# A change to a kernel

A Trainium2 kernel in raw Bass. Each change is traced through the code before it is run; then its result is given, and at the end why.

## The inputs

From the reference program:

~~~python
D_MODEL = 1024
BATCH = 1
SEQ = 256
DEPTH = 2
HGRN_HEADS = 4
HGRN_HEAD_DIM = 128
HGRN_WIDTH = HGRN_HEADS * HGRN_HEAD_DIM
HGRN_CHUNK = 64
SB_HEADS = 8
SB_HEAD_DIM = 64
SB_WIDTH = SB_HEADS * SB_HEAD_DIM
SB_BLOCK = 128
FFN_DIM = 3584
N_EXPERTS = 8
TOP_K = 2
RMS_EPS = 1e-6
IN_WIDTH = 4 * HGRN_WIDTH + 3 * SB_WIDTH + 2 * D_MODEL
GRID_W = 64
CTX_LEN = 256
HEAD_DIM = 64
MIX_WIDTH = D_MODEL
GROUP_WIDTH = MIX_WIDTH // 2
N_Q_HEADS = GROUP_WIDTH // HEAD_DIM
N_KV_HEADS = N_Q_HEADS // 4
KV_WIDTH = N_KV_HEADS * HEAD_DIM
HYENA_WIDTH = GROUP_WIDTH
HYENA_ORDER = 2
HYENA_SHORT_CONV = 3
HYENA_EMB = 33
HYENA_HIDDEN = 64
HYENA_DECAY_TARGET = 1e-2
HYENA_SHORT_DECAY_PCT = 0.3
HYENA_LONG_DECAY_PCT = 1.5
Q_BLOCK = 128
WINDOW = 128
NA_ROWS = 8
NA_COLS = 16
ROPE_THETA = 10000.0
EPS = 1e-6
NEG_INF = -1e30
N_EVEN = (DEPTH + 1) // 2
N_ODD = DEPTH // 2
EVEN_SPLITS = (GROUP_WIDTH, KV_WIDTH, KV_WIDTH, (HYENA_ORDER + 1) * HYENA_WIDTH, GROUP_WIDTH, HYENA_WIDTH)
def setup_inputs(seed=0):
    out = dict(first_inputs(seed))
    for name, value in second_inputs(seed + 1).items():
        if name != "x":
            out[name + "_2"] = value
    return out
def setup_inputs(seed=0):
    import zlib
    import numpy as np
    out = dict(_drawn_inputs(seed))
    spreads = {}
    factors = {'hgrn_lb_logits': 2.962,
     'hgrn_out_norm': 2.982,
     'glob_q_norm_2': 8.0,
     'glob_k_norm_2': 8.0,
     'hy_conv_b_2': 2.693,
     'win_q_norm_2': 8.0,
     'win_k_norm_2': 8.0,
     'win_sink_2': 8.0,
     'nat_q_norm_2': 8.0,
     'nat_k_norm_2': 8.0,
     'nat_rpb_2': 38.292}
    for name, (base, spread) in spreads.items():
        noise = np.random.default_rng([zlib.crc32(name.encode()), seed]).standard_normal(out[name].shape)
        drawn = base * np.exp(spread * noise) if base else spread * noise
        out[name] = jnp.asarray(drawn.astype(out[name].dtype))
    for name, factor in factors.items():
        out[name] = (out[name] * factor).astype(out[name].dtype)
    return out
~~~

## The kernel

This version passes the check below. Parts that the changes do not touch are left out, as marked.

~~~python
from contextlib import ExitStack
import numpy as np
import concourse.bass as bass
from concourse import mybir
F32 = mybir.dt.float32
F32R = mybir.dt.float32r
BF16 = mybir.dt.bfloat16
I32 = mybir.dt.int32
ACT = mybir.ActivationFunctionType
ALU = mybir.AluOpType
AX = mybir.AxisListType
P = 128
D = 1024
KD = D // P
S = 256
F = 3584
E = 8
PW = 2048
RING = 6
# ... lines 20 to 23 left out
IN1 = 22
IN2 = 13
ADA = 12
OUTP = 4
FSTEP = F // 256
FFN = 3 * FSTEP
# ... lines 30 to 33 left out
HQ, HF, HOG, SQ, SK, GA, GB = 0, 4, 8, 12, 16, 20, 28
# ... lines 35 to 42 left out
S_MIX, S_FFN, S_FIN, S_NG, S_ON, S_LB, S_QK, S_CW, S_CB, S_SINK, S_ADA, S_ROUT, S_COND, S_HYP = np.cumsum(
# ... lines 44 to 92 left out
def two_blocks(nc, panels, x_in, ctx_in, consts_in, small_in, dft_in, decay_in, pos_in, w1_in, w2_in, w3_in,
               skip_in, rpb_in, out):
    stack = ExitStack()
    with stack:
        def sb(name, words, parts=P, dt=F32):
            return stack.enter_context(nc.sbuf_tensor(name, [parts, words], dt))
        sems = {}
        def sem(name):
            if name not in sems:
                sems[name] = stack.enter_context(nc.semaphore(name))
            return sems[name]
        seen = {}
        def nth(eng, name, k=1):
            key = (eng.engine, name)
# ... lines 107 to 112 stand in the diff
        hT = sb("hT", KD * 512)
        at_proj = nc.sbuf_base
        proj = sb("proj", 26 * 512)
        at_yT = nc.sbuf_base
        yT = sb("yT", KD * 512)
        at_arena = nc.sbuf_base
# ... lines 119 to 126 left out
        stat = sb("stat", 16)
        rt = sb("rt", 400)
# ... lines 129 to 135 stand in the diff
        h_low = over("h_low", at_yT, KD * S, KD * S)
        xe_high = over("xe_high", at_hT, 0, KD * P)
# ... lines 138 to 143 stand in the diff
        c3 = cT[:, :].rearrange("p (k n) -> p k n", k=KD)
        ones1 = cst[:, K_ONE:K_ONE + 1]
        eps1 = cst[:, K_EPS:K_EPS + 1]
        def K(at, n=P):
            return cst[:, at:at + n]
        def bank(b, n=1):
            return ps[:, b:b + n, :].rearrange("p b n -> p (b n)")
        def slot(p, a, b):
            s = p % RING
            return ring[:, s * PW + a:s * PW + b]
# ... lines 154 to 158 left out
        def attention_units(layer):
            us = []
            def gqa(c, half, qt, stream, kind):
                r = slice(half * 64, half * 64 + 64)
                first = 0 if stream == 0 else 2
                us.append(dict(
# ... lines 165 to 167 left out
                    v=lambda n: proj[:, C_V * 512 + (first + n) * P + half * 64:][:, 0:64],
# ... lines 169 to 212 left out
        LANDED = [sem(f"panel_landed_{s}") for s in range(RING)]
        DONE = sem("panels_multiplied")
        def split(t, p, a, b):
            s = p % SPLIT
            return t[:, s * PW + a:s * PW + b]
        @block.sync
        def _(sp):
            def load(p, s):
                sp.dma_start(ring[:, s * PW:(s + 1) * PW], panels[bass.ds(p, 1), :, :].rearrange("a p n -> p (a n)")) \
                  .then_inc(LANDED[s], 16)
# ... lines 223 to 225 left out
            for s in range(RING):
                load(s, s)
            sp.dma_start(cT[:, :], ctx_in).then_inc(sem("context_landed"), 16)
            full = PANELS // RING
            with sp.Fori(1, full) as r:
                for s in range(RING):
                    sp.wait_ge(DONE, r * RING + (s - RING + 1))
                    load(r * RING + s, s)
            for p in range(full * RING, PANELS):
                sp.wait_ge(DONE, p - RING + 1)
                load(p, p % RING)
        @block.tensor
        def _(pe):
            at = [0]
            def mm(o, w, m, start, stop, skip=False):
                return nc.tensor.matmul(o, w, m, start=start, stop=stop, skip_group_check=skip)
            def landed(p, rounds=0):
                pe.wait_ge(LANDED[p % RING], 16 * (p // RING + 1) + rounds * 16)
            def take():
                p = at[0]
                at[0] += 1
                landed(p)
                return p
            def panel_T(p, b, n, rhs):
                for m in range(2):
                    o = bank(b)[:, m * 256:m * 256 + n] if n <= 256 else bank(b + m)
                    for k in range(KD):
                        last = mm(o, slot(p, k * 256 + m * P, k * 256 + (m + 1) * P), rhs(k), k == 0, k == KD - 1)
                return last
            def norm(streams=1):
                pe.wait_ge(sem("squares_ready"), nth(pe, "squares_ready"))
                for s in range(streams):
                    for k in range(KD):
# ... lines 259 to 278 stand in the diff
            def hgrn():
# ... lines 280 to 317 left out
            def stick():
                pe.wait_ge(sem("hgrn_done"), nth(pe, "hgrn_done"))
                for g in range(2):
# ... lines 321 to 325 left out
                    for i in range(4):
# ... lines 327 to 329 left out
                        qh = proj[r, (SQ + h // 2) * S:(SQ + h // 2 + 1) * S]
# ... lines 331 to 341 left out
                    for i in range(4):
# ... lines 343 to 346 left out
                        mm(o, v(0), w[:, 0:S], True, False)
# ... lines 348 to 367 stand in the diff
                    for j in range(2):
                        landed(p + j, r)
                        panel_T(p + j, 2 * j + f % 2, S, lambda k: h3[:, k, 0:S]).then_inc(DONE, 1)
                def down(p, f, r, count):
                    landed(p, r)
                    pe.wait_ge(sem("hidden_ready"), count)
                    for k in range(2):
                        for m in range(KD):
                            last = mm(bank(4 + m // 2)[:, (m % 2) * S:(m % 2 + 1) * S],
                                      slot(p, k * D + m * P, k * D + (m + 1) * P),
                                      hb[f % 2][:, k * S:(k + 1) * S], False, True, True)
                    last.then_inc(DONE, 1)
                er = e * (FFN // RING)
# ... lines 381 to 388 left out
                    down(p0 + 7, 1, er + i, e * FSTEP + i * 2 + 2)
# ... lines 390 to 399 stand in the diff
                def up(p, b, count):
                    pe.wait_ge(sem("panel_split"), count)
                    for m in range(2):
                        for k in range(KD):
                            last = mm3(bank(b)[:, m * S:(m + 1) * S], W(p, k * 256 + m * P, k * 256 + (m + 1) * P),
                                       (h_high[:, k * S:(k + 1) * S], h_low[:, k * S:(k + 1) * S]),
                                       k == 0, k == KD - 1)
                    last.then_inc(DONE, 1)
                def down(p, f, count, hidden):
                    pe.wait_ge(sem("panel_split"), count)
                    pe.wait_ge(sem("hidden_split"), hidden)
                    for k in range(2):
                        a = (f % 2) * 512 + k * S
                        for m in range(KD):
                            last = mm3(bank(4 + m // 2)[:, (m % 2) * S:(m % 2 + 1) * S],
                                       W(p, k * D + m * P, k * D + (m + 1) * P),
                                       (hid_high[:, a:a + S], hid_low[:, a:a + S]), False, True, True)
                    last.then_inc(DONE, 1)
# ... lines 418 to 431 left out
                up(p0 + 39, 3, 40)
# ... lines 433 to 439 stand in the diff
                                  sml[:, S_ROUT + k * 8:S_ROUT + k * 8 + 8], k == 0, k == KD - 1)
                last.then_inc(sem("logits_ready"), 1)
                for j in range(4):
# ... lines 443 to 445 left out
                    for c in range(4):
                        last = nc.tensor.transpose(bank(j)[:, c * P:(c + 1) * P],
                                                   h3[:, half * 4 + c, tb * P:(tb + 1) * P], K(K_ID))
# ... lines 449 to 477 left out
            def compact_expert(p0, e):
# ... lines 479 to 481 left out
                def up(p, b, count):
                    pe.wait_ge(sem("panel_split"), count)
                    for k in range(KD):
                        last = mm3(bank(b)[:, 0:S], (xe_high[:, k * P:(k + 1) * P], xe_low[:, k * P:(k + 1) * P]),
                                   W(p, k * 256, (k + 1) * 256), k == 0, k == KD - 1)
                    last.then_inc(DONE, 1)
# ... lines 488 to 493 left out
                def down(p, f, count, hidden):
                    pe.wait_ge(sem("panel_split"), count)
                    pe.wait_ge(sem("hidden_split"), hidden)
                    for k in range(2):
                        a = (f % 2) * 512 + k * P
                        for n in range(2):
                            last = mm3(bank(4 + n), (hid_high[:, a:a + P], hid_low[:, a:a + P]),
                                       W(p, k * D + n * 512, k * D + (n + 1) * 512), False, True, True)
                    last.then_inc(DONE, 1)
# ... lines 503 to 535 left out
            for layer in range(2):
                norm()
                project1()
                hgrn()
                stick()
# ... lines 541 to 547 stand in the diff
                else:
                    router()
                    many = pe.value_load(crowded[0:1, 0:1], min_val=0, max_val=1)
                    with pe.If(many == 1):
                        with pe.Fori(0, E) as e:
                            ffn(at[0], e)
                    with pe.Else():
                        with pe.Fori(0, E) as e:
                            compact_expert(at[0], e)
                        pe.wait_ge(sem("rows_copied"), E + 1)
                        scatter(E, 4 * E)
                    at[0] += E * FFN
            norm()
# ... lines 561 to 591 left out
            def adaln():
                if at[0] == BLOCK1:
# ... lines 594 to 596 left out
                for p in range(ADA):
                    q = take()
                    for k in range(KD):
                        last = mm(bank(1 + p // 2)[0:2, (p % 2) * 256:(p % 2 + 1) * 256], cond[:, 2 * k:2 * k + 2],
                                  slot(q, k * 256, (k + 1) * 256), k == 0, k == KD - 1)
                    last.then_inc(DONE, 1)
# ... lines 603 to 607 left out
            def project2(layer):
                pe.wait_ge(sem("h_mod_ready"), nth(pe, "h_mod_ready", 2 * KD))
                for p in range(IN2):
                    q = take()
# ... lines 612 to 633 left out
                    last.then_inc(DONE, 1)
# ... lines 635 to 733 left out
            def out2(layer):
                n = 512 if layer == 0 else S
                pe.wait_ge(sem("y2_ready"), nth(pe, "y2_ready"))
                for j in range(OUTP):
                    q = take()
                    for m in range(2):
                        for k in range(KD):
                            last = mm(bank(2 * j + m)[:, 0:n], slot(q, k * 256 + m * P, k * 256 + (m + 1) * P),
                                      y3[:, k, 0:n], k == 0, k == KD - 1)
                    last.then_inc(DONE, 1)
            pv_count = [0]
            hyena_filters()
            for layer in range(2):
                adaln()
                norm(2)
# ... lines 749 to 755 left out
        def _(act):
            chain = [0]
            def step(ins):
                chain[0] += 1
                ins.then_inc(sem("scalar_steps"), 1)
                act.wait_ge(sem("scalar_steps"), chain[0])
            def f(o, i, fn, **kw):
                return nc.scalar.activation(o, i, fn, **kw)
            panel = [0]
# ... lines 765 to 771 stand in the diff
                    act.wait_ge(sem("x_done"), nth(act, "x_done"))
                if streams == 2:
                    act.wait_ge(sem("context_landed"), 16)
                    step(f(h3[:, :, 0:S], x3, ACT.Square))
# ... lines 776 to 791 stand in the diff
                E = [e0, arena[:, 4096:5120]]
                act.wait_ge(sem("proj_even_copied"), 11 * (layer + 1))
                act.wait_ge(sem("proj_odd_copied"), 11 * (layer + 1))
# ... lines 795 to 811 left out
                for lv in range(8):
# ... lines 813 to 815 left out
                    f(v[:, :, 0, :], v[:, :, 0, :], ACT.Exp, scale=-1.0).then_inc(sem("level_decay_ready"), 1)
                act.wait_ge(sem("level_scores_ready"), nth(act, "level_scores_ready", 9))
                f(arena[:, 8192:8704], bank(4), ACT.Copy).then_inc(sem("cross_copied"), 1)
                act.wait_ge(sem("hgrn_o_ready"), nth(act, "hgrn_o_ready"))
                f(e0, bank(5, 2), ACT.Square).then_inc(sem("hgrn_o_squared"), 1)
                act.wait_ge(sem("hgrn_mean_square_ready"), nth(act, "hgrn_mean_square_ready"))
# ... lines 822 to 827 stand in the diff
                    act.wait_ge(sem("stick_z_ready"), nth(act, "stick_z_ready"))
                    step(f(L.rearrange("p (h t) -> p h t", h=4), ps[:, 0:4, 0:384], ACT.Abs))
                    step(f(L, L, ACT.Exp, scale=-1.0))
# ... lines 831 to 842 stand in the diff
                    act.wait_ge(DONE, more + (p + 1))
# ... lines 844 to 849 left out
            def high_part(p, before, rounds):
                act.wait_ge(LANDED[p % RING], rounds * 16 + 16 * (p // RING + 1))
                act.wait_ge(DONE, before + (p - 2))
                f(split(W_high, p, 0, PW), ring[:, (p % RING) * PW:(p % RING + 1) * PW], ACT.Copy) \
                    .then_inc(sem("panel_high"), 1)
            def silu_and_high(p0, e, before, n, src, made):
                sg = [arena[:, 0:n], arena[:, 512:512 + n]]
                eF, eR = e * FFN, e * (FFN // RING)
                def silu(p, f_, more):
                    act.wait_ge(DONE, more + (p + 1))
                    f(sg[f_ % 2], bank(f_ % 2)[:, 0:n], ACT.Silu).then_inc(sem("gate_activated"), 1)
                def hidden(f_, count):
                    act.wait_ge(sem(made), count)
                    a = (f_ % 2) * 512
                    f(hid_high[:, a:a + n], src(f_), ACT.Copy).then_inc(sem("hidden_high"), 1)
                silu(p0, 0, eF)
                for p in range(2, 5):
                    high_part(p0 + p, eF, eR)
                with act.Fori(0, FSTEP // 2 - 1) as i:
                    for j in range(1, 3):
                        silu(p0 + 3 * j - 1, j, eF + i * 6)
                        hidden(j - 1, before + i * 2 + j)
                        for p in range(3 * j + 2, 3 * j + 5):
                            high_part(p0 + p, eF + i * 6, eR + i)
                silu(p0 + 38, 1, eF)
                hidden(0, before + (FSTEP - 1))
# ... lines 876 to 884 stand in the diff
                silu_and_high(p0, 0, 0, 512, lambda f_: hb[f_ % 2], "hidden_made")
            def compact_expert(p0, e):
                high_part(p0, e * FFN, e * (FFN // RING))
                act.wait_ge(sem("tokens_gathered"), e + 1)
                f(xe_high[:, :], bank(2, 2), ACT.Copy).then_inc(sem("tokens_high"), 1)
                high_part(p0 + 1, e * FFN, e * (FFN // RING))
                silu_and_high(p0, e, e * FSTEP, 256, lambda f_: bank(6)[:, 0:S], "hidden_turned")
# ... lines 892 to 903 stand in the diff
                else:
                    act.wait_ge(sem("router_max_ready"), nth(act, "router_max_ready"))
                    for tb in range(2):
                        ins = f(rt[:, 16 + 8 * tb:24 + 8 * tb], rt[:, 8 * tb:8 * tb + 8], ACT.Exp,
                                bias=rt[:, 34 + tb:35 + tb])
                        if tb == 0:
                            step(ins)
                    ins.then_inc(sem("router_exp_ready"), 1)
                    act.wait_ge(sem("h_turned"), nth(act, "h_turned"))
                    f(hN, bank(0, 4), ACT.Copy).then_inc(sem("h_tokens_copied"), 1)
                    act.wait_ge(sem("slot_weights_ready"), nth(act, "slot_weights_ready"))
                    f(G[:, S:], bank(4, 4), ACT.Copy).then_inc(sem("slot_weights_copied"), 1)
                    act.wait_ge(sem("crowded_ready"), nth(act, "crowded_ready"))
                    many = act.value_load(crowded[0:1, 0:1], min_val=0, max_val=1)
                    with act.If(many == 1):
                        with act.Fori(0, E) as e:
                            ffn(panel[0], e)
                    with act.Else():
                        with act.Fori(0, E) as e:
                            compact_expert(panel[0], e)
                    panel[0] += E * FFN
            norm()
# ... lines 926 to 946 left out
            def project2(layer):
                for p in range(IN2):
                    multiplied(1)
# ... lines 950 to 956 left out
                    f(o, i, ACT.Copy).then_inc(sem("pair_copied"), 1)
# ... lines 958 to 976 left out
            def hyena():
                nat = proj[:, (C_HU + 4) * 512:(C_HU + 12) * 512]
                for j in range(8):
                    act.wait_ge(sem("natural_ready"), nth(act, "natural_ready"))
                    f(nat[:, j * 512:(j + 1) * 512], bank(j % 2), ACT.Copy).then_inc(sem("natural_copied"), 1)
            def attend(layer):
                us = attention_units(layer)
                n = len(us)
                def turned_copy(j):
# ... lines 986 to 989 left out
                    f(probsT(j)[:, 0:kk], bank(2 + j % 2)[:, 0:kk], ACT.Copy).then_inc(sem("probsT_ready"), 1)
# ... lines 991 to 1021 left out
            for layer in range(2):
                panel[0] += ADA
# ... lines 1024 to 1031 left out
                act.wait_ge(DONE, panel[0])
                f(arena[0:2, 6144:9216], ps[0:2, 1:7, :].rearrange("p b n -> p (b n)"), ACT.Copy) \
                    .then_inc(sem("ada_rows_copied"), 1)
                norm(streams=2)
# ... lines 1036 to 1040 left out
                panel[0] += OUTP
# ... lines 1042 to 1045 left out
        def _(pool):
# ... lines 1047 to 1060 left out
            for o in range(2):
# ... lines 1062 to 1068 left out
                pool.tensor_tensor(hm, a[:, :, 0, :], a[:, :, 1, :], ALU.subtract).then_inc(sem("taps_combined"), 1)
        @block.vector
        def _(dve):
            chain = [0]
            def step(ins):
                chain[0] += 1
                ins.then_inc(sem("vector_steps"), 1)
                dve.wait_ge(sem("vector_steps"), chain[0])
            V = nc.vector
            panel = [0]
            def multiplied(k):
                panel[0] += k
                dve.wait_ge(DONE, panel[0])
            def signal(ins, name):
                ins.then_inc(sem(name), 1)
                made[name] = made.get(name, 0) + 1
                dve.wait_ge(sem(name), made[name])
            made = {}
# ... lines 1087 to 1093 stand in the diff
                    o = h3[:, k, 0:S] if out3 is None else out3[:, k, :]
                    ins = V.scalar_tensor_tensor(o, x3[:, k, :], sml[:, col + k:col + k + 1], rstd[:, 0:S],
                                                 ALU.mult, ALU.mult)
                    if out3 is None:
                        signal(ins, name)
                    elif k < KD - 1:
# ... lines 1100 to 1111 stand in the diff
                E = [e0, lf]
                sc, cross = arena[:, 7168:8192], arena[:, 8192:8704]
                z = proj[:, HF * S:(HF + 4) * S]
                heads = lambda a: a.rearrange("p (h t) -> p h t", h=4)
                dve.wait_ge(sem("proj_even_copied"), 11 * (layer + 1))
                dve.wait_ge(sem("proj_odd_copied"), 11 * (layer + 1))
                if layer == 1:
                    step(V.tensor_tensor(lbs[:, 0:4], sml[:, S_LB + 4:S_LB + 8], sml[:, S_LB:S_LB + 4], ALU.subtract))
# ... lines 1120 to 1123 left out
                step(V.scalar_tensor_tensor(lf, z, 0.0, e0, ALU.min, ALU.subtract))
                if layer == 0:
                    signal(V.tensor_tensor(e0, lf, z, ALU.subtract), "key_exponent_ready")
                else:
                    step(V.scalar_tensor_tensor(lbs[:, 8:12], lbs[:, 0:4], 0.0, lbs[:, 4:8], ALU.min, ALU.subtract))
                    step(V.tensor_tensor(lbs[:, 12:16], lbs[:, 8:12], lbs[:, 0:4], ALU.subtract))
                    rest = lbs[:, 12:16].unsqueeze(2).to_broadcast([P, 4, S])
                    step(V.tensor_tensor(e0, lf, z, ALU.subtract))
                    signal(V.tensor_tensor(heads(e0), heads(e0), rest, ALU.add), "key_exponent_ready")
                    less = lbs[:, 0:4].unsqueeze(2).to_broadcast([P, 4, S])
                    step(V.tensor_tensor(heads(lf), heads(lf), less, ALU.subtract))
# ... lines 1135 to 1155 left out
                for lv in range(8):
# ... lines 1157 to 1160 left out
                    signal(V.tensor_tensor(v(E[lv % 2]), v(b), v(b)[:, :, B - 1:B].to_broadcast([P, 512 // B, 2 * B]),
                                           ALU.subtract), "level_exponent_ready")
# ... lines 1163 to 1175 left out
                for j in range(2):
# ... lines 1177 to 1181 left out
                    ins = V.tensor_tensor(y3[:, 2 * j:2 * j + 2, 0:S], t.rearrange("p (a n) -> p a n", a=2),
                                          g.rearrange("p (a n) -> p a n", a=2), ALU.mult)
                    if j == 0:
                        step(ins)
                    else:
# ... lines 1187 to 1192 stand in the diff
                    W = arena[:, g * 3072 + 1536:(g + 1) * 3072]
                    v = lambda a: a.rearrange("p (h t) -> p h t", h=4)
# ... lines 1195 to 1201 left out
                    signal(V.tensor_scalar(v(W), z, 0.0, None, ALU.min), "stick_exponent_ready")
                    dve.wait_ge(sem("stick_exp_ready"), nth(dve, "stick_exp_ready"))
# ... lines 1204 to 1211 stand in the diff
                    gb = proj[:, GB * S + j * 1024:GB * S + (j + 1) * 1024]
                    step(V.tensor_tensor(ga, ga, bank(4 * j, 2), ALU.mult))
# ... lines 1214 to 1219 stand in the diff
                    ins = V.tensor_tensor(o, o, bank(j), ALU.add)
                    if j < OUTP - 1:
                        step(ins)
                    else:
                        signal(ins, "x_done")
            def ffn(p0, e=0):
                sg = [arena[:, 0:512], arena[:, 512:1024]]
                hb = [arena[:, 1024:1536], arena[:, 1536:2048]]
                def gated(p, f, more, count):
                    dve.wait_ge(DONE, more + (p + 2))
# ... lines 1230 to 1236 left out
                dve.wait_ge(DONE, e * FFN + (p0 + FFN))
            def low_part(p, count):
                dve.wait_ge(sem("panel_high"), count)
                V.tensor_tensor(split(W_low, p, 0, PW), ring[:, (p % RING) * PW:(p % RING + 1) * PW],
                                split(W_high, p, 0, PW).bitcast(F32), ALU.subtract).then_inc(sem("panel_split"), 1)
            def hidden_and_low(p0, more, first, before, n, src):
                sg = [arena[:, 0:n], arena[:, 512:512 + n]]
                hb = [arena[:, 1024:1024 + n], arena[:, 1536:1536 + n]]
                def hidden(p, f, more, count):
                    dve.wait_ge(DONE, more + (p + 2))
# ... lines 1247 to 1249 left out
                def hidden_low(f, count):
                    dve.wait_ge(sem("hidden_high"), count)
                    a = (f % 2) * 512
                    V.tensor_tensor(hid_low[:, a:a + n], src(f), hid_high[:, a:a + n].bitcast(F32), ALU.subtract) \
                        .then_inc(sem("hidden_split"), 1)
                low_part(p0 + 2, first + 3)
                hidden(p0, 0, more, before + 1)
                low_part(p0 + 3, first + 4)
                low_part(p0 + 4, first + 5)
                with dve.Fori(0, FSTEP // 2 - 1) as i:
                    for j in range(1, 3):
                        hidden_low(j - 1, before + i * 2 + j)
                        low_part(p0 + 3 * j + 2, first + i * 6 + (3 * j + 3))
                        hidden(p0 + 3 * j - 1, j, more + i * 6, before + i * 2 + (j + 1))
                        low_part(p0 + 3 * j + 3, first + i * 6 + (3 * j + 4))
                        low_part(p0 + 3 * j + 4, first + i * 6 + (3 * j + 5))
                hidden_low(0, before + (FSTEP - 1))
                low_part(p0 + 41, first + 42)
# ... lines 1268 to 1274 stand in the diff
                                    ALU.subtract).then_inc(sem("h_split"), 1)
                low_part(p0 + 1, 2)
                hb = [arena[:, 1024:1536], arena[:, 1536:2048]]
                hidden_and_low(p0, 0, 0, 0, 512, lambda f: hb[f % 2])
# ... lines 1279 to 1290 stand in the diff
                    for j in range(4):
                        o = xT[:, j * 512:(j + 1) * 512]
                        ins = V.tensor_tensor(o, o, bank(4 + j), ALU.add)
                        if j < 3:
                            step(ins)
                        else:
                            signal(ins, "x_done")
# ... lines 1298 to 1328 left out
            for tb in range(2):
                ins = V.tensor_tensor(dg[:, :, tb, :], K(K_ID).unsqueeze(1).to_broadcast([P, 8, P]),
                                      rt[:, 200 + 8 * tb:208 + 8 * tb].unsqueeze(2).to_broadcast([P, 8, P]), ALU.mult)
                if tb == 0:
                    step(ins)
            signal(ins, "combine_diagonals_ready")
# ... lines 1335 to 1356 left out
            def compact_expert(p0, e):
                first = e * FFN + FFN
                low_part(p0, first + 1)
                dve.wait_ge(sem("tokens_high"), e + 1)
                V.tensor_tensor(xe_low[:, :], bank(2, 2), xe_high[:, :].bitcast(F32), ALU.subtract) \
# ... lines 1362 to 1579 left out
def kernel(**inputs):
# ... lines 1581 to 1584 left out
    at = 0
# ... lines 1586 to 1598 left out
    for layer in range(2):
# ... lines 1600 to 1614 left out
    for layer in range(2):
# ... lines 1616 to 1645 left out
    arrays = dict(
        panels=panels, x=tokens(a["x"]), ctx=tokens(a["ctx_2"]), consts=constants(), small=small, dft=dft_tables(),
        decay=decay_table(), position=position_table(), w1=a["hy_w1_2"][0], w2=a["hy_w2_2"][0], w3=a["hy_w3_2"][0],
        skip=a["hy_skip_2"].reshape(1024), rpb=a["nat_rpb_2"][0, :, :, ::-1].reshape(-1))
# ... lines 1650 to 1656 left out
~~~

## The check

Each version is built for the chip and then run in the instruction-level simulator with its race detector on. The run must end, and the outputs must be finite and agree with the reference within bounds. A version can fail by a data race, a semaphore race, a deadlock, NaN or inf, wrong values, a read of memory that it has not written, or a refusal by the build. The simulator fills memory that was never written with NaN and refuses most reads of bytes that still belong to an earlier tile.

## Change 1, to the kernel above

~~~diff
--- before.py
+++ after.py
@@ -107,6 +107,7 @@
             seen[key] = seen.get(key, 0) + k
             return seen[key]
         ring = sb("ring", RING * PW)
+        at_ring = nc.sbuf_base - 4 * RING * PW
         xT = sb("xT", KD * S)
         cT = sb("cT", KD * S)
         at_hT = nc.sbuf_base
@@ -129,7 +130,7 @@
         zrow = sb("zrow", 640, dt=BF16)
         ps = stack.enter_context(nc.psum_tensor("ps", [P, 8, 512], F32))
         def over(name, at, first, words):
-            return nc.alloc_sbuf_tensor_at(name, [P, words], F32R, offset=at + 4 * first)
+            return nc.alloc_sbuf_tensor_at(name, [P, words], F32R, offset=at + 4 * first)[:, :]
         W_high = over("W_high", at_proj, 0, SPLIT * PW)
         W_low = over("W_low", at_proj, SPLIT * PW, SPLIT * PW)
         h_high = over("h_high", at_yT, 0, KD * S)
@@ -138,6 +139,16 @@
         xe_low = over("xe_low", at_hT, KD * P, KD * P)
         hid_high = over("hid_high", at_arena, 2048, 1024)
         hid_low = over("hid_low", at_arena, 3072, 1024)
+        P_high = over("P_high", at_arena, 0, 4 * PW)
+        ring_low = over("ring_low", at_ring, 0, RING * PW)
+        h_parts = over("h_parts", at_hT, 0, KD * 512).rearrange("p (k n) -> p k n", k=KD)
+        y_parts = over("y_parts", at_yT, 0, KD * 512).rearrange("p (k n) -> p k n", k=KD)
+        def wide_high(p, a, b):
+            at = (1, 3, 0)[p % 3] * PW
+            return P_high[:, at + a:at + b]
+        def wide_low(p, a, b):
+            s = p % RING
+            return ring_low[:, s * PW + a:s * PW + b]
         h3 = hT[:, :].rearrange("p (k n) -> p k n", k=KD)
         y3 = yT[:, :].rearrange("p (k n) -> p k n", k=KD)
         x3 = xT[:, :].rearrange("p (k n) -> p k n", k=KD)
@@ -259,20 +270,33 @@
                         last = mm(bank(0)[:, s * S:(s + 1) * S], K(K_1024), h3[:, k, s * S:(s + 1) * S],
                                   k == 0, k == KD - 1)
                 last.then_inc(sem("mean_square_ready"), 1)
+            def mm3(o, w, m, start, stop, skip=False):
+                mm(o, w[0], m[0], start, False, skip)
+                mm(o, w[0], m[1], False, False, skip)
+                return mm(o, w[1], m[0], False, stop, skip)
+            def W1(q, a, b):
+                return wide_high(q, a, b), wide_low(q, a, b)
+            def parts(t, k, a=0, b=S):
+                return t[:, k, S + a:S + b], t[:, k, a:b]
+            def take_split():
+                p = at[0]
+                at[0] += 1
+                pe.wait_ge(sem("wide_panel_split"), nth(pe, "wide_panel_split"))
+                return p
             def project1():
-                pe.wait_ge(sem("h_ready"), nth(pe, "h_ready", KD))
+                pe.wait_ge(sem("h_parts_ready"), nth(pe, "h_parts_ready", 2))
                 for p in range(IN1):
-                    q = take()
+                    q = take_split()
                     if p >= 8:
                         copied = "proj_even_copied" if p % 2 == 0 else "proj_odd_copied"
                         pe.wait_ge(sem(copied), nth(pe, copied))
-                    if p < 18:
-                        last = panel_T(q, p % 8, S, lambda k: h3[:, k, 0:S])
-                    else:
-                        for tb in range(2):
-                            for k in range(KD):
-                                last = mm(bank(p % 8)[:, tb * S:(tb + 1) * S], h3[:, k, tb * P:(tb + 1) * P],
-                                          slot(q, k * 256, (k + 1) * 256), k == 0, k == KD - 1)
+                    for m in range(2):
+                        for k in range(KD):
+                            if p < 18:
+                                w, x = W1(q, k * 256 + m * P, k * 256 + (m + 1) * P), parts(h_parts, k)
+                            else:
+                                w, x = parts(h_parts, k, m * P, (m + 1) * P), W1(q, k * 256, (k + 1) * 256)
+                            last = mm3(bank(p % 8)[:, m * S:(m + 1) * S], w, x, k == 0, k == KD - 1)
                     last.then_inc(DONE, 1)
                 seen[(pe.engine, "proj_even_copied")] += 4
                 seen[(pe.engine, "proj_odd_copied")] += 4
@@ -348,20 +372,24 @@
                         last = mm(o[:, P:S], v(1), w[:, S:384], False, True)
                     last.then_inc(sem("stick_o_ready"), 1)
             def mix_out():
-                pe.wait_ge(sem("o_a_ready"), nth(pe, "o_a_ready"))
-                pe.wait_ge(sem("o_b_ready"), nth(pe, "o_b_ready", 2))
+                pe.wait_ge(sem("y_parts_ready"), nth(pe, "y_parts_ready", 3))
                 for j in range(2):
                     for br in range(2):
-                        q = take()
+                        q = take_split()
                         for m in range(4):
                             o = bank(4 * j + 2 * br + m // 2)[:, (m % 2) * S:(m % 2 + 1) * S]
                             for k in range(4):
-                                last = mm(o, slot(q, k * 512 + m * P, k * 512 + (m + 1) * P),
-                                          y3[:, 4 * br + k, 0:S], k == 0, k == 3)
+                                last = mm3(o, W1(q, k * 512 + m * P, k * 512 + (m + 1) * P),
+                                           parts(y_parts, 4 * br + k), k == 0, k == 3)
                         last.then_inc(DONE, 1)
-                pe.wait_ge(sem("mixed_ready"), nth(pe, "mixed_ready", 2))
+                pe.wait_ge(sem("h_parts_ready"), nth(pe, "h_parts_ready", 2))
                 for j in range(OUTP):
-                    panel_T(take(), j, S, lambda k: h3[:, k, 0:S]).then_inc(DONE, 1)
+                    q = take_split()
+                    for m in range(2):
+                        for k in range(KD):
+                            last = mm3(bank(j)[:, m * S:(m + 1) * S], W1(q, k * 256 + m * P, k * 256 + (m + 1) * P),
+                                       parts(h_parts, k), k == 0, k == KD - 1)
+                    last.then_inc(DONE, 1)
             def ffn(p0, e=0):
                 hb = [arena[:, 1024:1536], arena[:, 1536:2048]]
                 def up(p, f, r):
@@ -390,10 +418,6 @@
                 up(p0 + 38, 1, er)
                 down(p0 + 40, 0, er, e * FSTEP + (FSTEP - 1))
                 down(p0 + 41, 1, er, e * FSTEP + FSTEP)
-            def mm3(o, w, m, start, stop, skip=False):
-                mm(o, w[0], m[0], start, False, skip)
-                mm(o, w[0], m[1], False, False, skip)
-                return mm(o, w[1], m[0], False, stop, skip)
             def W(p, a, b):
                 return split(W_high, p, a, b), split(W_low, p, a, b)
             def dense_layer(p0):
@@ -433,7 +457,7 @@
                 down(p0 + 40, 0, 41, FSTEP - 1)
                 down(p0 + 41, 1, 42, FSTEP)
             def router():
-                pe.wait_ge(sem("h_ready"), nth(pe, "h_ready", KD))
+                pe.wait_ge(sem("h_ready"), nth(pe, "h_ready", 4 * KD))
                 for tb in range(2):
                     for k in range(KD):
                         last = mm(bank(1)[:, tb * 8:tb * 8 + 8], h3[:, k, tb * P:(tb + 1) * P],
@@ -541,7 +565,6 @@
                 mix_out()
                 norm()
                 if layer == 0:
-                    pe.wait_ge(sem("h_ready"), nth(pe, "h_ready", KD))
                     dense_layer(at[0])
                     at[0] += FFN
                     accs[0] += 2
@@ -765,7 +788,7 @@
             def multiplied(k):
                 panel[0] += k
                 act.wait_ge(DONE, panel[0])
-            def norm(first=False, streams=1):
+            def norm(first=False, streams=1, between=None):
                 if first:
                     act.wait_ge(sem("inputs_landed"), 48)
                 else:
@@ -776,16 +799,48 @@
                     f(h3[:, :, S:512], c3, ACT.Square).then_inc(sem("squares_ready"), 1)
                 else:
                     f(h3[:, :, 0:S], x3, ACT.Square).then_inc(sem("squares_ready"), 1)
+                if between:
+                    between()
                 act.wait_ge(sem("mean_square_ready"), nth(act, "mean_square_ready"))
                 n = streams * S
                 f(rstd[:, 0:n], bank(0)[:, 0:n], ACT.Sqrt, bias=eps1).then_inc(sem("root_ready"), 1)
+            def wide_part(p):
+                act.wait_ge(LANDED[p % RING], 16 * (p // RING + 1))
+                if p > 2:
+                    act.wait_ge(DONE, p - 2)
+                f(wide_high(p, 0, PW), ring[:, (p % RING) * PW:(p % RING + 1) * PW], ACT.Copy) \
+                    .then_inc(sem("wide_panel_high"), 1)
+            def half_parts(j):
+                f(h_parts[:, 4 * j:4 * j + 4, S:512], h3[:, 4 * j:4 * j + 4, 0:S], ACT.Copy) \
+                    .then_inc(sem("h_parts_high"), 1)
             def project1():
-                for p in range(0, IN1, 2):
+                p0 = panel[0]
+                for j in range(2):
+                    act.wait_ge(sem("h_ready"), nth(act, "h_ready", 4))
+                    half_parts(j)
+                wide_part(p0 + 1)
+                wide_part(p0 + 2)
+                for p in range(IN1):
                     multiplied(1)
-                    o = proj[:, p * 512:(p + 1) * 512]
-                    f(o, bank(p % 8), ACT.Copy, scale=0.125 if p * 2 in (SQ, SQ + 2) else 1.0) \
-                        .then_inc(sem("proj_even_copied"), 1)
-                    panel[0] += 1
+                    if p + 3 < IN1:
+                        wide_part(p0 + p + 3)
+                    if p % 2 == 0:
+                        o = proj[:, p * 512:(p + 1) * 512]
+                        f(o, bank(p % 8), ACT.Copy, scale=0.125 if p * 2 in (SQ, SQ + 2) else 1.0) \
+                            .then_inc(sem("proj_even_copied"), 1)
+            def mix_out():
+                p0 = panel[0]
+                wide_part(p0 + 2)
+                wide_part(p0 + 3)
+                wide_part(p0 + 4)
+                for j in range(2):
+                    act.wait_ge(sem("mixed_ready"), nth(act, "mixed_ready"))
+                    half_parts(j)
+                    if j == 0:
+                        wide_part(p0 + 5)
+                        wide_part(p0 + 6)
+                wide_part(p0 + 7)
+                panel[0] += 2 * OUTP
             def hgrn(layer):
                 q, kk = arena[:, 0:1024], arena[:, 1024:2048]
                 e0 = arena[:, 3072:4096]
@@ -822,6 +877,8 @@
                 f(E[1][:, 0:512], bank(4), ACT.Sqrt, bias=eps1)
                 f(E[1][:, 512:1024], bank(7), ACT.Sqrt, bias=eps1).then_inc(sem("hgrn_root_ready"), 1)
             def stick():
+                act.wait_ge(sem("hgrn_done"), nth(act, "hgrn_done"))
+                f(y_parts[:, 0:4, S:512], y3[:, 0:4, 0:S], ACT.Copy).then_inc(sem("y_parts_high"), 1)
                 for g in range(2):
                     L = arena[:, g * 3072:g * 3072 + 1536]
                     W = arena[:, g * 3072 + 1536:(g + 1) * 3072]
@@ -831,12 +888,10 @@
                     f(L, L, ACT.Ln, bias=ones1).then_inc(sem("stick_log_ready"), 1)
                     act.wait_ge(sem("stick_exponent_ready"), nth(act, "stick_exponent_ready"))
                     f(W, W, ACT.Exp).then_inc(sem("stick_exp_ready"), 1)
+                    wide_part(panel[0] + g)
                     act.wait_ge(sem("stick_o_ready"), nth(act, "stick_o_ready"))
-                    for c in range(2):
-                        ins = f(y3[:, 4 + 2 * g + c, 0:S], bank(4 + g)[:, c * S:(c + 1) * S], ACT.Copy)
-                        if c == 0:
-                            step(ins)
-                    ins.then_inc(sem("o_b_ready"), 1)
+                    f(y_parts[:, 4 + 2 * g:6 + 2 * g, S:512], bank(4 + g).rearrange("p (c n) -> p c n", c=2),
+                      ACT.Copy).then_inc(sem("y_parts_high"), 1)
             def ffn(p0, e=0):
                 sg = [arena[:, 0:512], arena[:, 512:1024]]
                 def silu(p, f_, more):
@@ -876,9 +931,8 @@
                 high_part(p0 + 41, eF, eR)
                 hidden(1, before + FSTEP)
             def dense_layer(p0):
-                high_part(p0, 0, 0)
                 for k in range(KD):
-                    act.wait_ge(sem("h_ready"), nth(act, "h_ready", 1 if k else KD + 1))
+                    act.wait_ge(sem("h_ready"), nth(act, "h_ready"))
                     f(h_high[:, k * S:(k + 1) * S], h3[:, k, 0:S], ACT.Copy).then_inc(sem("h_high_ready"), 1)
                 high_part(p0 + 1, 0, 0)
                 hb = [arena[:, 1024:1536], arena[:, 1536:2048]]
@@ -892,12 +946,12 @@
                 act.wait_ge(DONE, e * FFN + (p0 + FFN))
                 f(yS, bank(4, 2), ACT.Copy).then_inc(sem("rows_copied"), 1)
             for layer in range(2):
-                norm(first=layer == 0)
+                norm(first=layer == 0, between=lambda: wide_part(panel[0]))
                 project1()
                 hgrn(layer)
                 stick()
-                panel[0] += 2 * OUTP
-                norm()
+                mix_out()
+                norm(between=None if layer else lambda: high_part(panel[0], 0, 0))
                 if layer == 0:
                     dense_layer(panel[0])
                     panel[0] += FFN
@@ -1087,7 +1141,9 @@
             def announce(name):
                 dve.sem_inc(sem(name), 1)
                 made[name] = made.get(name, 0) + 1
-            def norm(col, out3=None, name="h_ready"):
+            def norm(col, out3=None, name="h_ready", between=None):
+                if between:
+                    between()
                 dve.wait_ge(sem("root_ready"), nth(dve, "root_ready"))
                 step(V.reciprocal(rstd[:, 0:S], rstd[:, 0:S]))
                 for k in range(KD):
@@ -1100,12 +1156,29 @@
                         step(ins)
                     else:
                         signal(ins, name)
+            def wide_part(p):
+                dve.wait_ge(sem("wide_panel_high"), nth(dve, "wide_panel_high"))
+                V.tensor_tensor(wide_low(p, 0, PW), ring[:, (p % RING) * PW:(p % RING + 1) * PW],
+                                wide_high(p, 0, PW).bitcast(F32), ALU.subtract).then_inc(sem("wide_panel_split"), 1)
+            def half_parts(j):
+                dve.wait_ge(sem("h_parts_high"), nth(dve, "h_parts_high"))
+                V.tensor_tensor(h_parts[:, 4 * j:4 * j + 4, 0:S], h3[:, 4 * j:4 * j + 4, 0:S],
+                                h_parts[:, 4 * j:4 * j + 4, S:512].bitcast(F32), ALU.subtract) \
+                    .then_inc(sem("h_parts_ready"), 1)
             def project1():
-                for p in range(1, IN1, 2):
-                    multiplied(2)
-                    o = proj[:, p * 512:(p + 1) * 512]
-                    V.tensor_scalar(o, bank(p % 8), 0.125 if p * 2 in (SQ, SQ + 2) else 1.0, None, ALU.mult) \
-                        .then_inc(sem("proj_odd_copied"), 1)
+                p0 = panel[0]
+                for j in range(2):
+                    half_parts(j)
+                wide_part(p0 + 1)
+                wide_part(p0 + 2)
+                for p in range(IN1):
+                    if p + 3 < IN1:
+                        wide_part(p0 + p + 3)
+                    if p % 2 == 1:
+                        multiplied(2)
+                        o = proj[:, p * 512:(p + 1) * 512]
+                        V.tensor_scalar(o, bank(p % 8), 0.125 if p * 2 in (SQ, SQ + 2) else 1.0, None, ALU.mult) \
+                            .then_inc(sem("proj_odd_copied"), 1)
             def hgrn(layer):
                 q, kk, b = arena[:, 0:1024], arena[:, 1024:2048], arena[:, 2048:3072]
                 e0, lf = arena[:, 3072:4096], arena[:, 4096:5120]
@@ -1187,6 +1260,9 @@
                         signal(ins, "o_a_ready")
                 announce("hgrn_done")
             def stick():
+                dve.wait_ge(sem("y_parts_high"), nth(dve, "y_parts_high"))
+                V.tensor_tensor(y_parts[:, 0:4, 0:S], y3[:, 0:4, 0:S], y_parts[:, 0:4, S:512].bitcast(F32),
+                                ALU.subtract).then_inc(sem("y_parts_ready"), 1)
                 strict = K(K_STRICT).unsqueeze(1).to_broadcast([P, 4, P])
                 for g in range(2):
                     L = arena[:, g * 3072:g * 3072 + 1536]
@@ -1204,8 +1280,18 @@
                     step(V.tensor_tensor(v(W)[:, :, 0:P], v(W)[:, :, 0:P], strict, ALU.mult))
                     signal(V.tensor_tensor(v(W)[:, :, S:384], v(W)[:, :, S:384], strict, ALU.mult),
                            "stick_weights_ready")
+                    wide_part(panel[0] + g)
+                    dve.wait_ge(sem("y_parts_high"), nth(dve, "y_parts_high"))
+                    V.tensor_tensor(y_parts[:, 4 + 2 * g:6 + 2 * g, 0:S],
+                                    bank(4 + g).rearrange("p (c n) -> p c n", c=2),
+                                    y_parts[:, 4 + 2 * g:6 + 2 * g, S:512].bitcast(F32), ALU.subtract) \
+                        .then_inc(sem("y_parts_ready"), 1)
             def mix_out():
                 dve.wait_ge(sem("gates_ready"), nth(dve, "gates_ready"))
+                p0 = panel[0]
+                wide_part(p0 + 2)
+                wide_part(p0 + 3)
+                wide_part(p0 + 4)
                 for j in range(2):
                     multiplied(2)
                     ga = proj[:, GA * S + j * 1024:GA * S + (j + 1) * 1024]
@@ -1214,6 +1300,11 @@
                     step(V.tensor_tensor(gb, gb, bank(4 * j + 2, 2), ALU.mult))
                     v = lambda a: a.rearrange("p (k n) -> p k n", k=4)
                     signal(V.tensor_tensor(h3[:, 4 * j:4 * j + 4, 0:S], v(ga), v(gb), ALU.add), "mixed_ready")
+                    half_parts(j)
+                    if j == 0:
+                        wide_part(p0 + 5)
+                        wide_part(p0 + 6)
+                wide_part(p0 + 7)
                 for j in range(OUTP):
                     multiplied(1)
                     o = xT[:, j * 512:(j + 1) * 512]
@@ -1268,7 +1359,6 @@
                 hidden(p0 + 38, 1, more, before + FSTEP)
                 hidden_low(1, before + FSTEP)
             def dense_layer(p0):
-                low_part(p0, 1)
                 for k in range(KD):
                     dve.wait_ge(sem("h_high_ready"), nth(dve, "h_high_ready"))
                     V.tensor_tensor(h_low[:, k * S:(k + 1) * S], h3[:, k, 0:S], h_high[:, k * S:(k + 1) * S].bitcast(F32),
@@ -1279,12 +1369,12 @@
                 dve.wait_ge(DONE, p0 + FFN)
             dve.wait_ge(sem("inputs_landed"), 48)
             for layer in range(2):
-                norm(S_MIX + layer * KD)
+                norm(S_MIX + layer * KD, between=lambda: wide_part(panel[0]))
                 project1()
                 hgrn(layer)
                 stick()
                 mix_out()
-                norm(S_FFN + layer * KD)
+                norm(S_FFN + layer * KD, between=None if layer else lambda: low_part(panel[0], 1))
                 if layer == 0:
                     dense_layer(panel[0])
                     panel[0] += FFN
~~~

### Trace

1. The hunks in order:
 - `at_ring`, and `over` now returns `[:, :]`.
 - New aliases: `P_high` (arena words 0-8191), `ring_low` (the ring), `h_parts` (hT), `y_parts` (yT), plus `wide_high` and `wide_low`.
 - PE: `mm3` moves up. `project1` and `mix_out` use three products, `take_split`, and the waits `h_parts_ready` and `y_parts_ready`. `router` waits 4*KD, and the dense wait on `h_ready` goes.
 - ACT: `norm(between)`, `wide_part`, `half_parts`, new `project1` and `mix_out`; stick copies into `y_parts`; `high_part(p0)` moves into the norm.
 - DVE: mirror changes. `low_part(p0,1)` moves into the norm.

2. Aliases. `at_ring = nc.sbuf_base - 4 * RING * PW` is taken just after `ring`; 4*6*2048 = 49152 bytes is the ring's per-partition size, so it points at the ring start, as `at_hT` (taken before its tensor) shows the base growing upward. `P_high` spans 8192 words; the arena is used up to word 9216. `h_parts` and `y_parts` take 4096 words, the size of hT and yT. No space is added. Old users slice (`xe_high[:, :]`, `split(...)`), which an AP also takes.

3. Who writes the low parts? `wide_low` overwrites the panel in place in the ring: low = ring - high. ACT reads the ring first and increments `wide_panel_high`; DVE waits for it. PE waits on `wide_panel_split`. The reload waits `DONE, r * RING + (s - RING + 1)`, which for panel p means DONE >= p-5, so panel p-6 is multiplied. That orders ACT, DVE and PE before the DMA.

4. High slots: `(1, 3, 0)[p % 3]`. Panels 0, 1, 2 go to words 2048, 6144, 0. Panel 3 reuses 2048 after `DONE, p - 2` = 1, so panel 0 is finished. Panel 21 waits for 19, so panel 18 is finished. Layer 1 begins at 30+42 = 72, 72%3 = 0, words 2048-4095, where `hid_high` and `hid_low` lay; ACT first waits `x_done`, behind `DONE, p0 + FFN`. Closed.

5. Does the order of splits match `take_split`, which counts only one per panel? DVE issues p0; p0+1, p0+2; p+3 for p = 0..18 (3..21): 22. Stick gives 22, 23; mix_out 24, 25, 26, 27, 28, 29. `multiplied(2)` eleven times makes DVE's `panel` p0+22 before stick. ACT's 22 single steps give the same, then `+= 2 * OUTP`. DVE adds 2+2+4. Both end at 30.

6. Can `project1` deadlock? PE panel 0 needs `h_parts_ready` 2: ACT waits `h_ready` 4 and 8, copies, DVE subtracts. ACT at p=0 waits DONE 1, then splits panel 3 with DONE 1. DVE at p=1 has split 3 and 4, then waits DONE 2 and copies bank 1. PE p=9 needs that copy, which does not depend on panel 9. The last trip p=21 has no split left; DVE waits DONE 22. The copies number 11 each, as hgrn's waits ask.

7. `h_parts` contents. High goes to `S:512`, low replaces `h3[..., 0:S]` after ACT's increment. Does anyone still need the old h? The remaining reader in `project1` uses `parts`. mix_out's DVE write of `h3` follows DONE 24, after project1. The next norm's Square waits `x_done`, after all eight mix panels.

8. `project1` arithmetic. For p<18, weights are W1 [128x128] and the moving side 256 tokens; for p>=18, tokens m*128 are stationary and 256 columns move, into half m of the bank, as before. `start` is set only on the first product of k=0, and m=1 opens after m=0 is complete, so the bank-wide clearing of written bits that the Trainium skill's PSUM page describes harms no open sum. Operands of each product are both F32R.

9. Stick. ACT waits `hgrn_done`, announced after DVE waited its own last write, and copies `y3[:, 0:4]`; DVE lowers it in place. For g=0, panel 22 (22%3=1) goes to words 6144-8191, outside L and W (0-6143); hgrn's `sc` there is finished with hgrn. For g=1, panel 23 goes to words 0-2047, which were g=0's L and W. ACT has already waited `stick_o_ready` of g=0, which follows PE's reads and `stick_weights_ready`. In layer 1, 94%3 = 1 gives the same slots. Scratch in the omitted stick lines is not visible.

10. Bank 4+g: ACT copies it, increments `y_parts_high`, and only then DVE subtracts from it, so the two never read the bank together; the PSUM page calls even read against read a collision. PE next writes banks 4 and 5 in mix_out, after `y_parts_ready` 3. The DVE instruction has one PSUM input, which is legal. Could DVE's wait starve? DVE signals `stick_weights_ready` first, PE then produces o, ACT copies: no cycle.

11. mix_out by numbers, layer 0. ACT: panel 24 needs DONE 22 and takes words 2048-4095, free since ACT saw the second `stick_o_ready`; 25 needs DONE 23; 26 needs 24. PE panels 22 and 23 have splits from stick and `y_parts_ready` 3, so DONE reaches 24. DVE computes mixed j=0 after DONE 24, ACT copies. Panel 27 needs 25, 28 needs 26; PE multiplies 24 and 25 without `h_parts`. Mixed j=1 follows DONE 26; PE then takes 26 and DONE is 27, which ACT's panel 29 needs. DVE's `half_parts(1)` stands before its `wide_part(p0 + 7)`. No cycle. Output banks 0-3 were read by DVE before `h_parts_ready`.

12. Moved dense parts. `high_part(30)` needs DONE 28, and ACT has passed `x_done` with 30; proj is then read by nobody, since stick, gates and mix are over. `low_part(panel[0], 1)` runs at DVE panel 30 and waits `panel_high` 1, which ACT increments before waiting on the mean square. DVE then reaches `root_ready`. PE still gets `panel_split` 1.

13. `h_ready` counts. DVE signals 8 per norm. ACT: 4, 8, then 9-16 in dense, then 20, 24. PE's router waits 32, the fourth norm's end. The removed dense wait: PE dense reads `h_high` and `h_low`, not h3; the `h_split` wait stands in omitted lines, while its increment is printed and follows `h_ready`. Bank 0 is read by the root before any `h_ready`, so the chain holds if that wait is there.

14. Weighing. All counts, slots and banks close on the printed lines. The riskiest new access is ACT's write of panel 23 to arena words 0-2047 during stick; `act.wait_ge(sem("stick_o_ready"), ...)` of g=0 closes it. Residual doubt lies in omitted stick and dense lines and builder treatment of the aliases. The forecast is that it passes.

Verdict before the run: it passes the check (chance of passing: 85 in 100).

### Result

The version passed the check.

## Why change 1 passed

A near version deadlocked:

~~~text
DeadlockException: Deadlock detected!
simulate(): machine quiescent with 58 timeline(s) still parked — deadlock:
  core 0 I-11002: parked on SemWait { wait: SyncWait { sync_type: semaphore, id: 106, ant_name: Some("panels_multiplied"), wait_mode: sem_ge_reg, wait_value: None, wait_reg: Some("SP_tmp_81") }, receive_overhead_ns: 0 }
  core 0 I-4129: parked on SemWait { wait: SyncWait { sync_type: semaphore, id: 132, ant_name: Some("h_ready"), wait_mode: sem_ge_imm, wait_value: Some(40), wait_reg: None }, receive_overhead_ns: 29 }
[cut]
~~~

From that version to this one:

~~~diff
--- before.py
+++ after.py
@@ -566,5 +566,4 @@
                 norm()
                 if layer == 0:
-                    pe.wait_ge(sem("h_ready"), nth(pe, "h_ready", KD))
                     dense_layer(at[0])
                     at[0] += FFN
~~~

The place that broke in the near version is the PE count of `h_ready`. `nth` adds each call's k to a running total. DVE signals KD = 8 per norm: 8, 16, 24 and 32 by the norm before the router. Before the change PE took 8 in each `project1`, 8 before `dense_layer` and 8 in `router`. Now `project1` waits on `h_parts_ready`, so `nth(pe, "h_ready", 4 * KD)` in `router` must carry all 32 alone.

The near version kept `pe.wait_ge(sem("h_ready"), nth(pe, "h_ready", KD))` before `dense_layer`. That wait asks for only 8, which the first norm already supplied; it then lifts the router's target to 8 + 32 = 40. Only 32 signals can have come, and any further ones would lie behind the router. The message prints exactly this: I-4129 parked on `h_ready` with `wait_value: Some(40)`, which by the printed counts is the router's wait, since no other printed wait on `h_ready` reaches 40. I-11002, parked on `panels_multiplied` through an SP register, is likely the panel reload, starved because PE stops incrementing DONE.

The rule is from the code: a cumulative wait must not exceed the increments that can precede it. Dense operands need no such wait if PE waits on `h_split`, whose increment follows ACT's own `h_ready` waits; that PE wait is left out.

The trace in hindsight. The forecast was right. Step 13 decided it: 8 signals per norm against "PE's router waits 32", recounted as 4 × 8 with no other PE `h_ready` wait printed. It did not spell out that the removed dense wait would have made 40; the near run shows that. Step 13 rested on the left-out PE wait for `h_split`, step 9 on unprinted stick scratch and step 10 on unprinted stick bank use; the pass settles these for the simulated run, and for the chip they are not run.

To carry over. When waits on a semaphore with a running count move to another semaphore, add up every remaining wait's share on that engine, and compare the last target with the increments that can come before it.
